# A change to a kernel

A Trainium2 kernel in raw Bass. Each change is traced through the code before it is run; then its result is given, and at the end why.

## The inputs

From the reference program:

~~~python
D_MODEL = 1024
BATCH = 1
SEQ = 512
DEPTH = 1
CHUNK = 64
POOL_GROUPS = 4
POOL_WINDOWS = (2, 4, 8, 16)
POOL_WIDTH = D_MODEL // 2
POOL_GROUP_DIM = POOL_WIDTH // POOL_GROUPS
SB_HEAD_DIM = 64
SB_HEADS = D_MODEL // 128
SB_WIDTH = SB_HEADS * SB_HEAD_DIM
SB_BLOCK = 128
MEM_LEN = 256
X_HEADS = 4
X_HEAD_DIM = D_MODEL // 16
X_WIDTH = X_HEADS * X_HEAD_DIM
N_BRANCHES = 3
D_FF = -(-8 * D_MODEL // (3 * 256)) * 256
RMS_EPS = 1e-6
IN_WIDTH = POOL_WIDTH + 3 * SB_WIDTH + X_WIDTH + N_BRANCHES * D_MODEL
DEPTH_2 = 2
N_MIXERS = 2
N_HGRN_LAYERS = (DEPTH_2 + 1) // 2
N_MLA_LAYERS = DEPTH_2 // 2
HGRN_EXPAND = 128
HGRN_HEADS = D_MODEL // HGRN_EXPAND
HGRN_VDIM = D_MODEL // HGRN_HEADS
HGRN_CHUNK = 64
MLA_HEADS = D_MODEL // 128
MLA_NOPE = 128
MLA_ROPE = 64
MLA_QK_HEAD = MLA_NOPE + MLA_ROPE
MLA_V_HEAD = 128
MLA_Q_LORA = D_MODEL // 4
MLA_KV_LORA = D_MODEL // 4
ROPE_THETA = 10000.0
Q_BLOCK = 128
D_FF_2 = 2816
FFN_CONV = 3
_drawn_inputs = setup_inputs
def setup_inputs(seed=0):
    out = dict(first_inputs(seed))
    for name, value in second_inputs(seed + 1).items():
        if name != "x":
            out[name + "_2"] = value
    return out
def setup_inputs(seed=0):
    import zlib
    import numpy as np
    out = dict(_drawn_inputs(seed))
    spreads = {}
    factors = {'pool_scale': 3.601,
     'norm_mem': 8.0,
     'norm_mix_post': 3.002,
     'norm_ffn_pre': 2.834,
     'norm_ffn_post': 4.221,
     'norm_mix_2': 5.392,
     'norm_ffn_2': 4.335,
     'hgrn_out_norm_2': 7.423,
     'mla_q_a_norm_2': 8.0,
     'mla_kv_a_norm_2': 8.0,
     'mla_q_norm_2': 8.0,
     'mla_k_norm_2': 8.0,
     'ffn_conv_b_2': 8.0}
    for name, (base, spread) in spreads.items():
        noise = np.random.default_rng([zlib.crc32(name.encode()), seed]).standard_normal(out[name].shape)
        drawn = base * np.exp(spread * noise) if base else spread * noise
        out[name] = __import__('jax').numpy.asarray(drawn.astype(out[name].dtype))
    for name, factor in factors.items():
        out[name] = (out[name] * factor).astype(out[name].dtype)
    return out
~~~

## The kernel

This version passes the check below. Parts that the changes do not touch are left out, as marked.

~~~python
from contextlib import ExitStack
import numpy as np
import concourse.bass as bass
from concourse import mybir
P = 128
S = 512
D = 1024
KD = D // P
M = 256
FF = 2816
NFF = FF // P
GROUPS = (12, NFF - 12)
# ... lines 13 to 15 left out
TILE = S
# ... lines 17 to 20 left out
WIDE = 3
# ... lines 22 to 52 left out
    def mark(self, *event):
        self.n += 1
        assert self.table.setdefault(event, self.n) == self.n, event
        return self.sem, 1
    def at(self, *event):
        return self.sem, self.table[event] if self.counted else 0
class NoInstruction:
    def then_inc(self, sem, by):
        return self
# ... lines 62 to 71 left out
    def wait_ge(self, sem, value):
        if self.real and self.met.get(id(sem), 0) < value:
            self.met[id(sem)] = value
            self.op.wait_ge(sem, value)
# ... lines 76 to 79 left out
class Memory:
# ... lines 81 to 93 left out
        self.ss = sb("sum_of_squares", TILE)
# ... lines 95 to 99 left out
        self.a_bank = ctx.enter_context(nc.psum_tensor("ps_attend", [P, 4 * 512], F32))
        self.T = Signal(sem("s_tensor_done"))
        self.A = Signal(sem("s_scalar_done"))
        self.V = Signal(sem("s_vector_done"))
# ... lines 104 to 117 left out
    def col(self, name, k=0, n=1):
        c = COL[name] + k
        return self.par[:, c:c + n]
    def gb(self, b, w=512, off=0):
        return self.g_bank[:, b * 512 + off:b * 512 + off + w]
    def ab(self, b, w=512, off=0):
        return self.a_bank[:, b * 512 + off:b * 512 + off + w]
    def bank(self, b, w=512):
        return self.gb(b, w) if b < 4 else self.ab(b - 4, w)
    def big_tile(self, k, n=1):
        return self.big[:, k * TILE:(k + n) * TILE]
    def high_tile(self, k):
        return self.bigr[:, k * TILE:(k + 1) * TILE]
    def sq_tile(self, k, width=TILE):
        return self.sq[:, k * TILE:k * TILE + width]
# ... lines 133 to 154 left out
def high_to(m, s, u):
    while s.unit <= min(u, m.n_units - 1):
        high(m, s)
# ... lines 158 to 162 left out
def products(m, t, out, base, pairs, start=True, stop=True):
    for n, (blk, xh, xl) in enumerate(pairs):
# ... lines 165 to 167 left out
        ins = t.op.matmul(out, m.wh[:, c:c + P], xl, start=False, stop=stop and n == len(pairs) - 1,
                          skip_group_check=True)
# ... lines 170 to 175 left out
        ins = products(m, t, out, base, pairs, start=q == 0, stop=q == 3)
# ... lines 177 to 187 left out
def tokens(ap, half):
    return ap[:, half[0] * HALF:(half[0] + 1) * HALF] if half else ap
def pe_wide(m, t, kb, events, xh, xl, bank=None, half=()):
    bank = bank or m.gb
# ... lines 192 to 194 left out
        ins = products(m, t, tokens(bank(b), half), base, [(kb, tokens(xh[:, sl], half), tokens(xl[:, sl], half))],
                       start=kb == 0 and half != (1,), stop=kb == KD - 1)
# ... lines 197 to 200 left out
def pe_sum_over_partitions(m, t, event, out, src):
    t.op.matmul(out, m.col("ones", 0, P), src, start=True, stop=True).then_inc(*m.T.mark(*event))
def act_rstd(m, s, event, out, ps, size):
    s.op.activation(out, ps, ACT.Ln, bias=m.col("eps"), scale=1.0 / size).then_inc(*m.A.mark(*event, "ln"))
# ... lines 205 to 208 left out
        ins = t.op.matmul(out, ones, x, start=n == 0, stop=n == 1, skip_group_check=True)
    ins.then_inc(*m.T.mark(*event))
def act_operand(m, s, stage, j, src, hi, gain, width=TILE):
    s.op.activation(hi, src, ACT.Identity, scale=gain).then_inc(*m.A.mark(stage, "high", j))
    act_square(m, s, stage, j, src, width)
def act_square(m, s, stage, j, src, width=TILE):
    if j == 0:
        s.op.activation(m.ss[:, 0:width], src, ACT.Square).then_inc(*m.A.mark(stage, "square", j))
        return
    if j > 2:
        s.wait_ge(*m.V.at(stage, "sum", j - 2))
    s.op.activation(m.sq_tile(j % 2, width), src, ACT.Square).then_inc(*m.A.mark(stage, "square", j))
# ... lines 221 to 224 left out
def dve_operand(m, v, stage, j, src, hi, lo, gain, width=TILE):
    dve_low(m, v, stage, j, src, hi, lo, gain)
    dve_square_sum(m, v, stage, j, width)
def dve_square_sum(m, v, stage, j, width=TILE):
    if j == 0:
        return
    v.wait_ge(*m.A.at(stage, "square", j))
    if j > 1:
        v.wait_ge(*m.V.at(stage, "sum", j - 1))
    v.op.tensor_tensor(m.ss[:, 0:width], m.ss[:, 0:width], m.sq_tile(j % 2, width), ALU.add)\
        .then_inc(*m.V.mark(stage, "sum", j))
# ... lines 236 to 240 left out
def pe_norm_start(m, t, stage, events):
    if stage == "hgrn":
        t.wait_ge(*m.A.at("ffn0out", "rstd", 1))
    for kb, half in pieces(stage):
        t.wait_ge(*low_done(m, stage, kb, half))
        if stage == "mla" and kb == 0:
            t.wait_ge(*m.V.at(stage, "residual", WIDE - 1))
        pe_wide(m, t, kb, events, m.nh, m.nl, half=half)
# ... lines 249 to 256 left out
def pe_total_of_squares(m, t, stage):
    for j in range(VECTOR_SUMS + 1, KD):
        t.wait_ge(*m.A.at(stage, "square", j))
        t.op.matmul(m.ab(3), m.col("ones", 0, P), square_place(m, j), start=j == VECTOR_SUMS + 1, stop=False,
                    skip_group_check=True)
    t.wait_ge(*m.V.at(stage, "sum", VECTOR_SUMS))
    t.op.matmul(m.ab(3), m.col("ones", 0, P), m.ss[:, :], start=False, stop=True, skip_group_check=True)\
        .then_inc(*m.T.mark(stage, "total"))
def pe_norm_total(m, t, stage):
    t.wait_ge(*m.V.at(stage, "sum", KD - 1))
    pe_sum_over_partitions(m, t, (stage, "total"), m.ab(3), m.ss[:, :])
def act_norm_start(m, s, stage, first):
    first = unit_of(m, *first)
    high_to(m, s, first + WIDE + (3 if stage == "ffn0" else 1))
    s.tables(LOGEXP)
    s.wait_ge(*m.T.at(stage, "total"))
# ... lines 273 to 276 left out
def dve_scaled(m, v, dst, ps, scale=1.0):
# ... lines 278 to 281 left out
def pe_keep_busy(m, t, bank, widths):
    for w in widths:
        t.op.matmul(bank[:, 0:w], m.col("ones", 0, P), m.col("levels", 0, w), start=True, stop=True)
def pe_first_busy(m, t):
    t.wait_ge(*m.V.at("first", "zeros"))
# ... lines 287 to 290 left out
        ins = t.op.transpose(bank[:, b * P:(b + 1) * P], src[:, b * P:(b + 1) * P], m.col("ident", 0, P))
# ... lines 292 to 299 left out
def pe_memory(m, t):
    pe_first_busy(m, t)
    t.wait_ge(m.s_gains, 16)
    for j in range(4):
        base = take_unit(m, t) if j else 0
        for kb in range(KD):
            if j == 0:
                t.wait_ge(*m.V.at("first", "low"))
# ... lines 308 to 315 left out
def pe_memory_total(m, t):
    t.wait_ge(*m.V.at("mem", "sum", KD - 1))
# ... lines 318 to 327 left out
def act_start(m, s):
# ... lines 329 to 333 left out
    def squares(stage):
        for j in range(KD):
            (src, _, _), _ = start_tile(m, stage, j)
            if stage == "in" and j == KD // 2:
                s.wait_ge(*m.V.at("mem", "sum", KD - 1))
            s.op.activation(start_square(m, stage, j), src, ACT.Square).then_inc(*m.A.mark(stage, "square", j))
    s.tables(LOGEXP)
    s.wait_ge(m.s_raw[0], 16)
    for half in range(2):
        sl = slice(half * UNIT // 2, (half + 1) * UNIT // 2)
        ins = s.op.activation(m.wh[:, sl], m.raw[:, sl], ACT.Copy)
        if half == 0:
            ins.then_inc(*m.A.mark("first", "high"))
# ... lines 347 to 358 left out
    s.wait_ge(*m.T.at("mem", "total"))
    act_rstd(m, s, ("mem", "rstd"), m.rstd2[:, 0:M], m.ab(2, M), D)
def dve_start(m, v):
# ... lines 362 to 370 left out
    def sums(stage, out):
        for j in range(1, KD):
            v.wait_ge(*m.A.at(stage, "square", j))
            if j > 1:
                v.wait_ge(*m.V.at(stage, "sum", j - 1))
            v.op.tensor_tensor(out, out if j > 1 else start_square(m, stage, 0), start_square(m, stage, j), ALU.add)\
                .then_inc(*m.V.mark(stage, "sum", j))
    v.op.memset(m.rstd[:, :], 0.0).then_inc(*m.V.mark("first", "zeros"))
    sl = slice(0, UNIT // 2)
    v.wait_ge(*m.A.at("first", "high"))
    v.op.tensor_tensor(m.wl[:, sl], m.raw[:, sl], m.wh[:, sl].bitcast(F32), ALU.subtract).then_inc(*m.V.mark("first", "low"))
# ... lines 382 to 409 left out
    src, dst = p, a
    for _ in range(g + 1):
        src, dst = dst, (b if dst is a else a)
    return p, a, b, src, dst
def pe_pool(m, t, g):
    bank = pool_bank(g)
    *_, src, _ = pool_tiles(m, g)
    t.wait_ge(*m.V.at("pool", "mixed", g))
    t.op.matmul(m.gb(bank), m.col("w_mix", g * P, P), src, start=True, stop=True).then_inc(*m.T.mark("pool", g))
# ... lines 419 to 422 left out
    s.op.activation(dst, m.gb(pool_bank(g)), ACT.Identity, scale=m.col("pool_scale", g))\
# ... lines 424 to 432 left out
def dve_pool(m, v, g, between):
# ... lines 434 to 438 left out
    elif g:
        v.wait_ge(*m.T.at("in", "total"))
    dve_scaled(m, v, p, m.gb(pool_bank(g))).then_inc(*m.V.mark("pool", "token", g))
    v.wait_ge(*m.V.at("pool", "token", g))
    src, dst = p, a
    for k in range(g + 1):
        w = 1 << k
        v.op.tensor_copy(dst[:, 0:w], src[:, 0:w])
        v.op.tensor_tensor(dst[:, w:S], src[:, w:S], src[:, 0:S - w], ALU.add).then_inc(*m.V.mark("pool", "sum", g, k))
        if k == 0:
            between()
        v.wait_ge(*m.V.at("pool", "sum", g, k))
        src, dst = dst, (b if dst is a else a)
# ... lines 452 to 454 left out
    v.op.scalar_tensor_tensor(out=src, in0=src, scalar=1.0 / (2 << g), in1=p, op0=ALU.mult, op1=ALU.subtract)\
        .then_inc(*m.V.mark("pool", "mixed", g))
# ... lines 457 to 459 left out
def pe_cross(m, t):
    keys, vals, xq, prob, pt = cross_tiles(m)
    def tile(tb, half):
        bank = pool_bank(tb + 1)
        if half == 0 and bank < 2:
            t.wait_ge(*m.V.at("cross", "q", bank))
# ... lines 466 to 468 left out
        pe_tile(m, t, event, m.gb(bank), m.nh, m.nl, (2 * half, 2 * half + 1))
    def scores(tb):
        if tb:
            t.wait_ge(*m.A.at("cross", "exp", tb - 1))
        for h in range(4):
            r, tile = 64 * (h % 2), h // 2
            ins = t.op.matmul(m.ab(h % 2, M, (h // 2) * M), xq[r:r + 64, tile * TILE + tb * P:tile * TILE + (tb + 1) * P],
                              keys[r:r + 64, tile * M:(tile + 1) * M], start=h < 2, stop=h >= 2, skip_group_check=True)
# ... lines 477 to 498 left out
    for j in range(2):
        for h in (2 * j, 2 * j + 1):
            k, r = (h % 2) * 2 + h // 2, 64 * (h % 2)
            for mb in range(2):
                ins = t.op.matmul(m.a_bank[r:r + 64, j * 512:(j + 1) * 512],
                                  vals[:, j * M + mb * P + r:j * M + mb * P + r + 64],
                                  pt[:, (2 * k + mb) * TILE:(2 * k + mb + 1) * TILE], start=mb == 0, stop=mb == 1,
                                  skip_group_check=True)
# ... lines 507 to 509 left out
    for u in range(2):
        base = take_unit(m, t)
        for k in range(4):
            j = 4 * u + k
            t.wait_ge(*m.V.at("cross", "low", 1))
            if u:
                t.wait_ge(*m.A.at("cross", "kept", j - 4))
# ... lines 517 to 519 left out
            products(m, t, kept_bank(m, k), base, pairs).then_inc(*(m.T.mark("cross", "kept", j) if k < 3 else
                                                            m.U.mark("cross", "kept", j)))
# ... lines 522 to 524 left out
def act_cross(m, s):
# ... lines 526 to 552 left out
    y = m.big_tile(0, KD)
    for u in range(2):
# ... lines 555 to 557 left out
        for k in range(4):
            j = 4 * u + k
            s.wait_ge(*(m.T.at("cross", "kept", j) if k < 3 else m.U.at("cross", "kept", j)))
            s.op.activation(y[:, j * TILE:(j + 1) * TILE], kept_bank(m, k), ACT.Copy).then_inc(*m.A.mark("cross", "kept", j))
# ... lines 562 to 600 left out
def stick_tiles(m):
    c = KD + 4
    lg = [m.big[:, c * TILE + n * ZW:c * TILE + (n + 1) * ZW] for n in range(2)]
    return m.big_tile(KD), m.big_tile(KD + 1), m.big_tile(KD + 2), m.big_tile(KD + 3), lg
# ... lines 605 to 618 left out
        ins = s.op.activation(stick_stacks(m, hh)[1][rows[0 if own else 1], :], q[rows[0], :], ACT.Copy)
# ... lines 620 to 625 left out
        ins = s.op.activation(stick_stacks(m, hh)[0][own, :], k[own, :], ACT.Copy)
# ... lines 627 to 642 left out
        ins = v.op.tensor_tensor(keys[other, :], k[own, :], keys[own, :].bitcast(F32), ALU.subtract)
# ... lines 644 to 648 left out
def pe_stick_scores(m, t, i, hh):
# ... lines 650 to 654 left out
    else:
        t.wait_ge(*m.A.at("cross", "kept", 7))
# ... lines 657 to 660 left out
    for kb in (0, 1, 3, 2):
        out, sl = zb[:, ZOFF[kb]:ZOFF[kb] + S - kb * P], slice(kb * P, (kb + 1) * P)
        t.op.matmul(out, keys[:, sl], queries[:, kb * P:S], start=kb != 3, stop=False, skip_group_check=True)
        t.op.matmul(out, keys[:, sl], m.ql[:, kb * P:S], start=False, stop=False, skip_group_check=True)
    for kb in range(TB):
        ins = t.op.matmul(zb[:, ZOFF[kb]:ZOFF[kb] + P], ident, mask, start=False, stop=False, skip_group_check=True)
    ins.then_inc(*m.T.mark("stick", "scores", i, hh))
def pe_stick_suffix(m, t, i, hh):
# ... lines 669 to 671 left out
    for x in stick_split(m):
        for kb in range(TB):
            for j in range(kb, TB):
                o = ZOFF[kb] + (j - kb) * P
                ins = t.op.matmul(zb[:, o:o + S - j * P], neg_tri if j == kb else neg_ones, x[:, ZOFF[j]:ZOFF[j] + S - j * P],
                                  start=False, stop=False, skip_group_check=True)
    ins.then_inc(*m.T.mark("stick", "suffix", i, hh))
def pe_stick_values(m, t, i):
# ... lines 680 to 682 left out
    for kb in range(TB):
        for hh in range(2):
            r, x = 64 * hh, lg[hh]
            ins = t.op.matmul(m.a_bank[r:r + 64, 3 * 512 + kb * P:4 * 512], vtok[:, kb * P + r:kb * P + r + 64],
                              x[:, ZOFF[kb]:ZOFF[kb] + S - kb * P], start=kb == 0, stop=kb == 3, skip_group_check=True)
# ... lines 688 to 691 left out
    for half in range(2):
# ... lines 693 to 704 left out
def pe_stick(m, t, i):
    vt = stick_tiles(m)[2]
    for n, name in enumerate(("q", "k", "v")):
        if i:
            t.wait_ge(*(m.V.at("stick", "pooled", i - 1, 0) if n == 2 else m.V.at("stick", f"gate{2 * n}", i - 1, 1)))
        elif n == 2:
            t.wait_ge(*m.A.at("cross", "kept", 6))
# ... lines 712 to 718 left out
    t.wait_ge(*(m.V.at("stick", "low", i - 1) if i else m.A.at("cross", "kept", 7)))
# ... lines 720 to 753 left out
def act_stick(m, s, i):
    vtok = stick_tiles(m)[3]
    keep = [m.rstd2, m.ss[:, :]]
    first = unit_of(m, "stick", "v", i) - 2
# ... lines 758 to 761 left out
    def gate2(half):
        s.wait_ge(*m.V.at("stick", "gate2", i, half))
        s.op.activation(m.sq_tile(half), m.sq_tile(half), ACT.Sigmoid).then_inc(*m.A.mark("stick", "gate2", i, half))
    high_to(m, s, first + (4 if i else 3))
# ... lines 766 to 769 left out
    high_to(m, s, first + 5)
# ... lines 771 to 774 left out
    high_to(m, s, first + 6)
# ... lines 776 to 780 left out
    high_to(m, s, first + 7)
    gate2(0)
    high_to(m, s, first + 8)
    act_stick_weights(m, s, i, 0)
    high_to(m, s, first + 9)
# ... lines 786 to 789 left out
    high_to(m, s, first + 10)
# ... lines 791 to 796 left out
def dve_stick(m, v, i):
# ... lines 798 to 800 left out
    keep = [m.rstd2, m.ss[:, :]]
    y = lambda half: m.big_tile(2 * i + half)
    def softplus(hh):
        v.wait_ge(*m.A.at("stick", "ln", i, hh))
        v.op.scalar_tensor_tensor(out=lg[hh], in0=zb, scalar=0.0, in1=lg[hh], op0=ALU.max, op1=ALU.add)\
# ... lines 806 to 811 left out
    def gate2(half):
        v.wait_ge(*m.U.at("stick", "gate2", i, half))
        dve_scaled(m, v, m.sq_tile(half), m.gb(1)).then_inc(*m.V.mark("stick", "gate2", i, half))
        v.wait_ge(*m.A.at("stick", "gate2", i, half))
        v.wait_ge(*m.A.at("cross", "kept", 7))
        v.op.tensor_tensor(y(half), y(half), m.sq_tile(half), ALU.mult).then_inc(*m.V.mark("stick", "gated", i, half))
    def pooled(half):
# ... lines 819 to 823 left out
        v.op.tensor_tensor(y(half), y(half), keep[half], ALU.add).then_inc(*m.V.mark("merged", 2 * i + half))
# ... lines 825 to 860 left out
def act_merge(m, s):
    for j in range(0, KD, 2):
        for n in range(2):
# ... lines 864 to 866 left out
            s.op.activation(m.sq_tile(n), m.sq_tile(n), ACT.Sigmoid).then_inc(*m.A.mark("merge", "gate", j + n))
# ... lines 868 to 870 left out
        for n in range(2):
            s.wait_ge(*m.V.at("merged", "all", j + n))
            s.op.activation(m.high_tile(j + n), m.big_tile(j + n), ACT.Copy).then_inc(*m.A.mark("merge", "high", j + n))
def dve_merge(m, v):
    for j in range(0, KD, 2):
        for n in range(2):
# ... lines 877 to 879 left out
            dve_scaled(m, v, m.sq_tile(n), m.gb(n)).then_inc(*m.V.mark("merge", "gate", j + n))
            if j == 0 and n == 0:
                dve_stick_low_out(m, v, 3)
        for n in range(2):
            y = m.big_tile(j + n)
            v.wait_ge(*(m.U if n else m.T).at("merge", "out", j + n))
            v.wait_ge(*m.A.at("merge", "gate", j + n))
            v.op.tensor_tensor(m.sq_tile(n), m.sq_tile(n), m.gb(2 + n), ALU.mult)\
# ... lines 888 to 890 left out
            v.op.tensor_tensor(y, y, m.sq_tile(n), ALU.add).then_inc(*m.V.mark("merged", "all", j + n))
# ... lines 892 to 894 left out
def mixed_bank(m, j):
    return m.ab(j) if j < WIDE else m.gb(j % 4)
def pe_project_mix(m, t):
    hi, lo = m.bigr[:, 0:8 * TILE], m.bigr[:, 8 * TILE:16 * TILE]
    for kb in range(KD):
        t.wait_ge(*m.V.at("merge", "low", kb))
        pe_wide(m, t, kb, [("mixed", j) for j in range(WIDE)], hi, lo, m.ab)
    for j in range(WIDE, KD - 1):
        t.wait_ge(*(m.V.at("merge", "gate", 2 + j) if 3 < j < 6 else m.V.at("merge", "gated", 7 if j == 3 else 6)))
        pe_tile(m, t, ("mixed", j), mixed_bank(m, j), hi, lo)
    base = take_unit(m, t)
    for half in range(2):
        t.wait_ge(*m.A.at("mixed", "kept", 0 if half else 3))
        for kb in range(KD):
            pair = (kb, tokens(m.high_tile(kb), (half,)), tokens(m.high_tile(8 + kb), (half,)))
            ins = products(m, t, last_mixed(m, half), base, [pair], start=kb == 0, stop=kb == KD - 1)
            if half and kb == 4:
                pe_half_total(m, t, "mixed", 0)
        ins.then_inc(*(m.U.mark("mixed", KD - 1) if half else m.T.mark("mixed", KD - 1, 0)))
    t.unit += 1
    pe_half_total(m, t, "mixed", 1)
def last_mixed(m, half):
    return tokens(m.ab(0) if half else m.gb(3), (half,))
def half_total(m, stage, half):
# ... lines 919 to 940 stand in the diff
    high_to(m, s, first + WIDE)
    for j in range(KD - 1):
        f = m.big_tile(j)
        high_to(m, s, first + SLOTS + j)
        if j == 0:
            s.wait_ge(*m.V.at("merge", "low", 7))
        s.wait_ge(*m.U.at("mixed", j))
        s.op.activation(f, mixed_bank(m, j), ACT.Copy).then_inc(*m.A.mark("mixed", "kept", j))
        s.wait_ge(*m.A.at("mixed", "kept", j))
        act_square(m, s, "mixed", j, f)
    s.wait_ge(*m.T.at("mixed", KD - 1, 0))
    act_half_square(m, s, "mixed", 0, last_mixed(m, 0))
    act_half_rstd(m, s, "mixed", 0)
    s.wait_ge(*m.U.at("mixed", KD - 1))
    act_half_square(m, s, "mixed", 1, last_mixed(m, 1))
# ... lines 956 to 964 stand in the diff
    late = fourth_unit(m, stage)
    for n, (j, half) in enumerate(pieces(stage)):
        src, hi, _ = residual_tile(m, j)
        s.wait_ge(*m.V.at(stage, "residual", j, *half))
        s.op.activation(tokens(hi, half), tokens(src, half), ACT.Identity, scale=m.col(gain, j))\
            .then_inc(*m.A.mark(*piece_event(stage, "high", j, half)))
        if n == 0 and stage == "ffn0":
            act_half_rstd(m, s, before, 1)
        if stage == "hgrn" and j >= GPSIMD_LOWS:
            s.op.activation(scaled_tile(m, j), src, ACT.Identity, scale=m.col(gain, j))\
                .then_inc(*m.A.mark(stage, "scaled", j))
        if stage == "hgrn" and half != (0,):
            s.op.activation(square_place(m, j), src, ACT.Square).then_inc(*m.A.mark(stage, "square", j))
        elif half != (0,) and j < 3:
            act_square(m, s, stage, j, src)
        if j == (4 if stage == "ffn0" else 2):
            high_to(m, s, late)
    if stage == "ffn0":
        for j in range(3, KD):
            act_square(m, s, stage, j, residual_tile(m, j)[0])
def dve_branch(m, v, before, stage, j, half, post_gain):
    h, f = tokens(residual_tile(m, j)[0], half), tokens(branch_tile(m, stage, j), half)
    for n in half or (0, 1):
        v.wait_ge(*m.A.at(before, "rstd", n))
    v.op.scalar_tensor_tensor(out=f, in0=f, scalar=m.col(post_gain, j), in1=tokens(m.rstd2, half), op0=ALU.mult,
                              op1=ALU.mult).then_inc(*m.V.mark(stage, "branch", j, *half))
    v.wait_ge(*m.V.at(stage, "branch", j, *half))
    v.op.tensor_tensor(h, h, f, ALU.add).then_inc(*m.V.mark(stage, "residual", j, *half))
def dve_last_branch(m, v, post_gain):
    j, h, f = KD - 1, residual_tile(m, KD - 1)[0], m.big_tile(KD - 1)
    for half in ((0,), (1,)):
        v.op.scalar_tensor_tensor(out=tokens(f, half), in0=last_mixed(m, *half), scalar=m.col(post_gain, j),
                                  in1=tokens(m.rstd2, half), op0=ALU.mult, op1=ALU.mult)\
            .then_inc(*m.V.mark("ffn0", "branch", j, *half))
    v.wait_ge(*m.V.at("ffn0", "branch", j, 1))
    v.op.tensor_tensor(h, h, f, ALU.add).then_inc(*m.V.mark("ffn0", "residual", j))
def dve_post_norm(m, v, before, stage, post_gain, gain):
    todo = pieces(stage)
    def low(j, half):
        if stage == "hgrn" and j >= GPSIMD_LOWS:
            return
        src, hi, lo = (tokens(x, half) for x in residual_tile(m, j))
# ... lines 1007 to 1009 left out
    if stage == "ffn0":
        low(*todo[0])
    for n, (j, half) in enumerate(todo):
        if stage == "ffn0" and n == 0:
            continue
        if stage == "ffn0" and j == KD - 1:
# ... lines 1016 to 1018 left out
        if n > (stage == "ffn0"):
            low(*todo[n - 1])
    low(*todo[-1])
    if stage == "ffn0":
        dve_unit_low(m, v, fourth_unit(m, stage))
    if stage == "hgrn":
        for j in range(1, VECTOR_SUMS + 1):
            v.wait_ge(*m.A.at(stage, "square", j))
            if j > 1:
                v.wait_ge(*m.V.at(stage, "sum", j - 1))
            v.op.tensor_tensor(m.ss[:, :], m.ss[:, :], square_place(m, j), ALU.add).then_inc(*m.V.mark(stage, "sum", j))
    else:
        for j in range(1, KD):
            dve_square_sum(m, v, stage, j)
def fourth_unit(m, stage):
    return unit_of(m, *(("ffn0", "up", 0, 0, 0) if stage == "ffn0" else ("hgrn", "f", 0))) + WIDE
def units_by_vector(m):
    return fourth_unit(m, "ffn0"), fourth_unit(m, "hgrn") - 1, unit_of(m, "mla", "values", 1, TB - 1)
# ... lines 1037 to 1041 left out
def ffn_first(n, g, idx, half):
    return g == 0 and 2 * idx + half < WIDE
# ... lines 1044 to 1047 left out
def ffn_y(m, n, idx, half):
    return m.ab(2 * (idx % 2) + half) if n else m.big_tile(8 + 2 * (idx % 2) + half)
def ffn_gate(m, idx):
    return m.big_tile(8 + 2 * (idx % 2))
def ffn_product(m, n, idx):
    return ffn_y(m, n, idx, 1) if n else ffn_gate(m, idx)
def pe_down_bank_free(m, t, n, g, b):
    stage, count = f"ffn{n}", GROUPS[g]
# ... lines 1056 to 1059 left out
    elif g:
        t.wait_ge(*m.A.at(stage, "kept", 0, b))
    else:
        t.wait_ge(*m.A.at(stage, "rstd"))
def pe_ffn(m, t, n):
    stage = f"ffn{n}"
    pe_norm_start(m, t, stage, [(stage, "up", 0, k // 2, k % 2) for k in range(WIDE)])
    for g, count in enumerate(GROUPS):
        for idx in range(count):
            for half in range(2):
# ... lines 1070 to 1076 left out
                elif g and n == 0:
                    t.wait_ge(*m.A.at(stage, "kept", 0, b))
# ... lines 1079 to 1089 left out
        for quad in quads:
            for idx in range(2):
                t.wait_ge(*m.V.at(stage, "low", g, idx))
                for b in quad:
                    if idx == 0:
                        pe_down_bank_free(m, t, n, g, b)
                    ins = products(m, t, m.bank(b), bases[idx], [(b, *ffn_operand(m, idx))], start=idx == 0, stop=False)
# ... lines 1097 to 1099 left out
        for idx in range(2, count - 2):
            base = take_unit(m, t)
            t.wait_ge(*m.V.at(stage, "low", g, idx))
            for b in range(KD):
                ins = products(m, t, m.bank(b), base, [(b, *ffn_operand(m, idx))], start=False, stop=False)
# ... lines 1105 to 1108 left out
        if n:
            for b in range(KD):
                ins = products(m, t, m.bank(b), bases[0], [(b, *ffn_operand(m, count - 2))], start=False, stop=False)
            ins.then_inc(*m.U.mark(stage, "down", g, count - 2))
        for b in range(KD):
            if not n:
                ins = products(m, t, m.bank(b), bases[0], [(b, *ffn_operand(m, count - 2))], start=False, stop=False)
                if b == KD - 1:
                    ins.then_inc(*m.U.mark(stage, "down", g, count - 2))
            products(m, t, m.bank(b), bases[1], [(b, *ffn_operand(m, count - 1))], start=False)\
# ... lines 1119 to 1122 left out
def act_ffn(m, s, n):
    stage = f"ffn{n}"
# ... lines 1125 to 1128 left out
    for g, count in enumerate(GROUPS):
        s.tables(SILU)
        for idx in range(count):
            for half in range(2):
                y, c = ffn_y(m, n, idx, half), 22 * half + tile0 + idx
                s.wait_ge(*m.V.at(stage, "scaled", g, idx, half))
                if n:
# ... lines 1136 to 1139 left out
                    s.op.activation(y, m.sq_tile(half), ACT.Identity, bias=m.col(f"conv_b{n - 1}", c),
                                    scale=m.col(f"conv_w{n - 1}", 88 + c)).then_inc(*m.A.mark(stage, "tap2", g, idx, half))
                high_to(m, s, unit_of(m, stage, "up", g, idx, half) + SLOTS)
                if half == 0:
                    if n:
                        s.wait_ge(*m.V.at(stage, "tap0", g, idx, half))
                    s.op.activation(ffn_gate(m, idx), y, ACT.Silu).then_inc(*m.A.mark(stage, "silu", g, idx))
            s.wait_ge(*m.V.at(stage, "product", g, idx))
            if g:
                s.wait_ge(*ffn_out(m, stage, 0, KD - 1))
            s.op.activation(m.high_tile(idx), ffn_product(m, n, idx), ACT.Copy).then_inc(*m.A.mark(stage, "high", g, idx))
        if g:
            s.tables(LOGEXP)
        last = unit_of(m, stage, "out", g, KD - 1)
        if n == 1 and g == 0:
            high_to(m, s, last - 3)
            act_rope(m, s)
        high_to(m, s, last + (SLOTS - 1 if n else SLOTS - 2))
        for j in range(KD):
            if n == 0 and g == 0:
                s.wait_ge(*ffn_out(m, stage, g, j))
                s.op.activation(m.big_tile(j), m.bank(j), ACT.Copy).then_inc(*m.A.mark(stage, "kept", g, j))
# ... lines 1162 to 1173 stand in the diff
                act_operand(m, s, "mla", j, h, hi, m.col("g_mix2_1", j))
        tile0 += count
    if n == 0:
        for half in range(2):
            act_half_rstd(m, s, "ffn0out", half)
def dve_ffn(m, v, n):
    stage = f"ffn{n}"
    if n == 0:
        dve_raw_bounds(m, v)
    v.wait_ge(*m.A.at(stage, "rstd"))
    tile0 = 0
    for g, count in enumerate(GROUPS):
        for idx in range(count):
            x = ffn_product(m, n, idx)
            if n == 0 and g == 0 and idx == 1:
                dve_lower_bounds(m, v)
            for half in range(2):
                y, u, c = ffn_y(m, n, idx, half), m.sq_tile(half), 22 * half + tile0 + idx
                v.wait_ge(*m.U.at(stage, "up", g, idx, half))
                dve_scaled(m, v, u if n else y, ffn_bank(m, n, g, idx, half))\
                    .then_inc(*m.V.mark(stage, "scaled", g, idx, half))
                if n:
                    w = lambda tap: m.col(f"conv_w{n - 1}", 44 * tap + c)
                    v.wait_ge(*m.A.at(stage, "tap2", g, idx, half))
                    v.op.scalar_tensor_tensor(out=y[:, 1:S], in0=u[:, 0:S - 1], scalar=w(1), in1=y[:, 1:S], op0=ALU.mult,
                                              op1=ALU.add).then_inc(*m.V.mark(stage, "tap1", g, idx, half))
                    v.wait_ge(*m.V.at(stage, "tap1", g, idx, half))
                    v.op.scalar_tensor_tensor(out=y[:, 2:S], in0=u[:, 0:S - 2], scalar=w(0), in1=y[:, 2:S], op0=ALU.mult,
                                              op1=ALU.add).then_inc(*m.V.mark(stage, "tap0", g, idx, half))
# ... lines 1203 to 1210 left out
        for j in range(KD):
            f, (h, _, _) = m.big_tile(j), residual_tile(m, j)
            if n == 0 and g:
                out = branch_tile(m, "hgrn", j)
                v.wait_ge(*ffn_out(m, stage, g, j))
                v.wait_ge(*m.A.at(stage, "kept", 0, KD - 1))
                if j < KD - 1:
                    v.op.tensor_tensor(out, f, m.bank(j), ALU.add).then_inc(*m.V.mark(stage, "kept", g, j))
                    if j:
                        dve_square_sum(m, v, stage + "out", j - 1)
                else:
                    dve_last_kept(m, v)
            elif n == 1 and g:
                dve_residual(m, v, "mla", j, m.bank(j), ffn_out(m, stage, g, j), "g_mix2_1")
            elif n:
                v.wait_ge(*ffn_out(m, stage, g, j))
                if g:
                    v.wait_ge(*m.V.at(stage, "residual", 0, KD - 1))
                v.op.tensor_tensor(h, h, m.bank(j), ALU.add).then_inc(*m.V.mark(stage, "residual", g, j))
        tile0 += count
def dve_last_kept(m, v):
    f, ps = m.big_tile(KD - 1), m.bank(KD - 1)
# ... lines 1233 to 1250 stand in the diff
    v.op.tensor_tensor(h, h, ps, ALU.add).then_inc(*m.V.mark(stage, "residual", j))
    for k in ((j - 1,) if j < KD - 1 else (j - 1, j)):
        if k >= 0:
            src, hi, lo = residual_tile(m, k)
            dve_operand(m, v, stage, k, src, hi, lo, m.col(gain, k))
def pe_fourth_tile(m, t, stage, tile, quarters):
    begun = quarters[0] > 0
    base = take_unit(m, t, 0 if begun else WIDE)
    pairs = [(kb, m.high_tile(tile + kb), m.high_tile(tile + 8 + kb)) for q in quarters for kb in (2 * q, 2 * q + 1)]
    ins = products(m, t, m.gb(3), base, pairs, start=not begun, stop=begun)
    if begun:
        ins.then_inc(*m.U.mark(stage, "projected", WIDE))
        t.unit += 1
def pe_project_out(m, t, stage, rest):
    for j in range(WIDE + 1, KD):
        t.wait_ge(*m.V.at(stage, "residual", j - 4))
        pe_tile(m, t, (stage, "projected", j), m.gb(j % 4), *rest)
    for j in (4, 5, 6):
        t.wait_ge(*m.V.at(stage, "residual", j))
def act_project_out(m, s, stage, gain):
    first = unit_of(m, stage, "projected", 0)
    for j in range(KD):
        high_to(m, s, first + max(j + 3, 4))
# ... lines 1274 to 1282 left out
def dve_lower_bounds(m, v):
# ... lines 1284 to 1291 left out
    v.op.tensor_scalar(oml, lb, -1.0, 1.0, ALU.mult, ALU.add).then_inc(*m.V.mark("bounds"))
# ... lines 1293 to 1296 left out
class Head:
    def __init__(self, m, i=0):
        t, n = m.big_tile, i % 2
# ... lines 1300 to 1304 left out
        places = [t(17), m.sq_tile(0), m.sq_tile(1), m.col("w_mix", 0, S)]
# ... lines 1306 to 1325 left out
def pe_attend(m, t, i):
    x = Head(m, i)
    bank = out_bank(m, i)
# ... lines 1329 to 1332 left out
    t.wait_ge(*m.V.at("hgrn", "kept", i, LAST))
    for c in range(TB):
        t.op.matmul(bank[:, c * P:(c + 1) * P], x.vtok[:, c * P:(c + 1) * P], x.diag[:, c * P:(c + 1) * P], start=c == 0,
                    stop=False, skip_group_check=True)
    for c, a, b in ((0, 0, 384), (1, 384, 640), (2, 640, 768)):
        ins = t.op.matmul(bank[:, (c + 1) * P:(c + 1) * P + b - a], x.vtok[:, c * P:(c + 1) * P], x.cross[:, a:b], start=False,
                          stop=c == 2, skip_group_check=True)
# ... lines 1340 to 1342 left out
def pe_finish(m, t, i):
    hi, lo, ones = head_squares(m)
    if i:
        t.wait_ge(*m.A.at("hgrn", "cross", i))
    if i == KD - 1:
        t.wait_ge(*m.A.at("hgrn", "head_square", i))
        pe_sum_over_partitions(m, t, ("hgrn", "total", i), m.ab(1), m.ss[:, :])
    else:
        t.wait_ge(*m.A.at("hgrn", "ones"))
        t.wait_ge(*m.V.at("hgrn", "square_low", i))
        pe_split_sum(m, t, ("hgrn", "total", i), m.ab(1), ones, (hi, lo))
def pe_pairs(m, t, left, right, event, bank, w):
    n = max(w, 32)
    for c in range(0, S, P):
        for o in range(0, P, n if w < 32 else 2 * n):
            rows = slice(c + o, c + o + n)
            cols = rows if w < 32 else slice(c + o + n, c + o + 2 * n)
            ins = t.op.matmul(m.ab(bank)[o:o + n, cols], left[:, rows], right[:, cols], start=c == 0, stop=c == S - P,
                              skip_group_check=True)
    ins.then_inc(*m.T.mark(*event))
def pe_level(m, t, i, n):
    x = Head(m, i).xs[n]
    t.wait_ge(*m.V.at("hgrn", "factors", i, n))
    if n > 1:
        t.wait_ge(*m.V.at("hgrn", "kept", i, n - 2))
# ... lines 1368 to 1372 left out
def pe_across(m, t, i):
# ... lines 1374 to 1380 left out
    for kk, qq, out, first in ((kb[:, 0:P], qf[:, P:2 * P], 0, 1), (x.k0, qf[:, 2 * P:3 * P], 128, 0),
                               (x.k0, x.q3, 256, 0), (kb[:, P:2 * P], qf[:, 2 * P:3 * P], 384, 0),
                               (kb[:, P:2 * P], x.q3, 512, 1), (kb[:, 2 * P:3 * P], qf[:, 3 * P:4 * P], 640, 0)):
        ins = t.op.matmul(m.ab(1, P, out), kk, qq, start=bool(first), stop=False, skip_group_check=True)
    ins.then_inc(*m.T.mark("hgrn", "cross", i))
def pe_head(m, t, i):
# ... lines 1387 to 1391 left out
        pe_tile(m, t, ("hgrn", "f", i + 1), f_bank(m, i + 1), m.nh, m.nl)
    def q_tile(quarters):
        t.wait_ge(*(m.A.at("hgrn", "o", i - 1) if i else m.V.at("hgrn", "q", 0)))
        pe_tile(m, t, ("hgrn", "q", i + 1), m.gb(1), m.nh, m.nl, quarters)
# ... lines 1396 to 1398 left out
        pe_tile(m, t, ("hgrn", "g", i), m.gb(3), m.nh, m.nl, quarters)
    def v_tile(quarters):
        t.wait_ge(*m.A.at("hgrn", "vtok", i))
        pe_tile(m, t, ("hgrn", "v", i + 1), m.gb(2), m.nh, m.nl, quarters)
# ... lines 1403 to 1443 left out
    for n in range(4, len(LEVELS)):
# ... lines 1445 to 1452 left out
        if i == 0 and n in (4, 6):
            pe_keep_busy(m, t, m.gb(0), (512, 512) if n == 4 else (512, 512, 512))
def pe_project_step(m, t, kb):
# ... lines 1456 to 1459 left out
    pe_wide(m, t, kb, [("ffn1", "projected", j) for j in range(WIDE)], m.bigr[:, 0:8 * TILE], m.bigr[:, 8 * TILE:16 * TILE])
# ... lines 1461 to 1473 left out
def act_attend(m, s, i):
    x = Head(m, i)
    s.wait_ge(*m.T.at("hgrn", "out", i))
    if i:
        s.wait_ge(*m.T.at("hgrn", "total", i - 1))
        s.wait_ge(*m.V.at("hgrn", "low_out", i - 1))
    s.op.activation(m.ss[:, :], out_bank(m, i), ACT.Square).then_inc(*m.A.mark("hgrn", "head_square", i))
    s.op.activation(x.o, out_bank(m, i), ACT.Copy).then_inc(*m.A.mark("hgrn", "o", i))
    if i < KD - 1:
        s.wait_ge(*m.A.at("hgrn", "head_square", i))
        s.op.activation(head_squares(m)[0], m.ss[:, :], ACT.Copy).then_inc(*m.A.mark("hgrn", "square_high", i))
def act_head_rstd(m, s, i):
    s.tables(LOGEXP)
    s.wait_ge(*m.T.at("hgrn", "total", i))
# ... lines 1488 to 1492 left out
    s.op.activation(m.high_tile(i), Head(m).o, ACT.Copy).then_inc(*m.A.mark("hgrn", "high_out", i))
# ... lines 1494 to 1514 left out
    s.op.activation(tile, tile, ACT.Silu).then_inc(*m.A.mark("hgrn", what, i))
def act_head(m, s, i):
# ... lines 1517 to 1519 left out
    if last:
        high_to(m, s, u + WIDE)
# ... lines 1522 to 1553 left out
    high_to(m, s, u + 5 if not last else u + WIDE + 1)
# ... lines 1555 to 1557 left out
def act_recurrence(m, s):
    x = Head(m)
    act_norm_start(m, s, "hgrn", ("hgrn", "f", 0))
    s.op.activation(head_squares(m)[2], m.col("ones", 0, P), ACT.Copy).then_inc(*m.A.mark("hgrn", "ones"))
# ... lines 1562 to 1578 left out
    before = level_before(i, n, 4)
# ... lines 1580 to 1582 left out
    v.op.tensor_tensor(x1, g1, mid, ALU.subtract).then_inc(*m.V.mark("hgrn", "distances", i, n))
# ... lines 1584 to 1589 left out
    v.op.tensor_tensor(xs, xs, left_and_right(x.pair, w), ALU.mult).then_inc(*m.V.mark("hgrn", "factors", i, n))
def dve_keep_level(m, v, i, n):
# ... lines 1592 to 1596 left out
    v.wait_ge(*(m.V.at("hgrn", "kept", i, n - 1) if n else m.V.at("hgrn", "kept_own", i)))
    dve_wait_only(m, v)
    v.op.copy_predicated(part(Head(m).diag), mask, part(m.ab(level_bank(n)))).then_inc(*m.V.mark("hgrn", "kept", i, n))
def dve_wait_only(m, v):
    v.op.tensor_copy(m.small[:, 48:49], m.small[:, 16:17])
def dve_forget(m, v, i):
    x = Head(m, i)
    v.wait_ge(*m.A.at("hgrn", "f", i))
    v.op.tensor_scalar(x.tmp, x.tmp, m.small[:, 32 + i:33 + i], m.small[:, 16 + i:17 + i], ALU.mult, ALU.add)\
# ... lines 1606 to 1609 left out
    v.op.tensor_scalar(x.key, x.tmp, -1.0, 1.0, ALU.mult, ALU.add).then_inc(*m.V.mark("hgrn", "key", i))
    v.op.tensor_scalar(x.tmp, x.tmp, 2.0 ** -63, None, ALU.max).then_inc(*m.V.mark("hgrn", "forget", i))
def dve_cum(m, v, i):
# ... lines 1613 to 1616 left out
    v.op.tensor_tensor_scan(x.cum, m.col("scan_keep", 0, S), x.tmp, 0.0, ALU.mult, ALU.add)\
# ... lines 1618 to 1648 left out
    v.op.tensor_tensor(x.o, x.o, x.sg, ALU.mult).then_inc(*m.V.mark("hgrn", "gated", i))
# ... lines 1650 to 1656 left out
    v.op.tensor_tensor(x.qf, x.qs, x.eg, ALU.mult).then_inc(*m.V.mark("hgrn", "qf", i))
    v.wait_ge(*m.A.at("hgrn", "to_end", i))
    v.op.tensor_tensor(x.kb, x.kb, x.key, ALU.mult).then_inc(*m.V.mark("hgrn", "decayed", i))
# ... lines 1660 to 1663 left out
def dve_head_square_low(m, v, i):
    hi, lo, _ = head_squares(m)
    v.wait_ge(*m.A.at("hgrn", "square_high", i))
    if i:
        v.wait_ge(*m.T.at("hgrn", "total", i - 1))
    v.op.tensor_tensor(lo, m.ss[:, :], hi.bitcast(F32), ALU.subtract).then_inc(*m.V.mark("hgrn", "square_low", i))
# ... lines 1670 to 1685 left out
    v.op.tensor_tensor(blocks(x.kb), end, blocks(x.cum), ALU.subtract).then_inc(*m.V.mark("hgrn", "to_end", i))
# ... lines 1687 to 1746 left out
def dve_rope(m, v):
# ... lines 1748 to 1772 left out
    v.op.tensor_scalar(cos, cos, -2.0, 1.0, ALU.mult, ALU.add).then_inc(*m.V.mark("rope"))
# ... lines 1774 to 1796 left out
def pe_latent(m, t):
    x = Latent(m)
    def total(j, bank, src):
# ... lines 1800 to 1808 left out
def act_latent_rstd(m, s, j, out, bank):
    s.wait_ge(*m.T.at("mla", "total_in", j))
    s.op.activation(out, m.ab(bank), ACT.Ln, bias=m.col("eps2"), scale=1.0 / 256).then_inc(*m.A.mark("mla", "ln_in", j))
    s.wait_ge(*m.A.at("mla", "ln_in", j))
    s.op.activation(out, out, ACT.Exp, scale=-0.5).then_inc(*m.A.mark("mla", "rstd_in", j))
def act_latent(m, s):
    x = Latent(m)
    first = unit_of(m, "mla", "in", 0)
    high_to(m, s, first + WIDE + 1)
    s.tables(LOGEXP)
    def square(j):
        s.wait_ge(*m.U.at("mla", "in", j))
        s.op.activation(x.squares[j], m.gb(j), ACT.Square).then_inc(*m.A.mark("mla", "square_in", j))
# ... lines 1822 to 1827 left out
    s.wait_ge(*m.T.at("mla", "total"))
# ... lines 1829 to 1840 left out
    s.op.activation(x.krsq[R64, :], x.kr[R64, :], ACT.Square).then_inc(*m.A.mark("mla", "square_kr"))
    s.op.activation(x.ident, m.col("ident", 0, P), ACT.Copy)
    s.op.activation(x.mask, m.col("mla_mask", 0, P), ACT.Copy).then_inc(*m.A.mark("mla", "matrices"))
def dve_latent(m, v):
    x = Latent(m)
    def first_square(j):
        v.wait_ge(*m.A.at("mla", "square_in", j))
        v.wait_ge(*m.V.at("mla", "sum", KD - 1))
        v.op.scalar_tensor_tensor(out=x.squares[j], in0=m.ss[:, :], scalar=EPS * 256 / D, in1=x.squares[j], op0=ALU.mult,
                                  op1=ALU.add).then_inc(*m.V.mark("mla", "sum_in", j))
# ... lines 1851 to 1908 left out
def act_front(m, s, h):
    x = Latent(m, h)
    for name in front_order(h):
        s.wait_ge(*m.U.at("mla", "front", name, h))
        if name == "k":
            if h:
                s.wait_ge(*m.T.at("mla", "total_k", h - 1))
            s.op.activation(x.sqk, m.gb(2), ACT.Square).then_inc(*m.A.mark("mla", "square_k", h))
        elif name == "q":
            if h:
                s.wait_ge(*m.T.at("mla", "total_q", h - 1))
            s.op.activation(x.sqq, m.gb(0), ACT.Square).then_inc(*m.A.mark("mla", "square_q", h))
# ... lines 1921 to 1923 left out
        else:
            if h:
                s.wait_ge(*m.V.at("mla", "sum_q", h - 1))
            s.op.activation(x.sqr[R128, :], m.gb(1)[R128, :], ACT.Square).then_inc(*m.A.mark("mla", "square_r", h))
def dve_front(m, v, h):
    x = Latent(m, h)
    def sum_k():
        v.wait_ge(*m.A.at("mla", "square_k", h))
        v.wait_ge(*m.A.at("mla", "square_kr"))
        v.op.tensor_tensor(x.sqk[R64, :], x.sqk[R64, :], x.krsq[R64, :], ALU.add).then_inc(*m.V.mark("mla", "sum_k", h))
# ... lines 1934 to 1941 left out
    v.op.tensor_tensor(x.sqq[R128, :], x.sqq[R128, :], x.sqr[R128, :], ALU.add).then_inc(*m.V.mark("mla", "sum_q", h))
# ... lines 1943 to 1968 left out
    s.op.activation(x.rq, m.gb(0, TB), ACT.Ln, bias=m.col("eps192")).then_inc(*m.A.mark("mla", "ln_q", h))
# ... lines 1970 to 2000 left out
    for n, (src, (hi, lo)) in enumerate(((x.kn, x.k_parts), (x.krn, x.kr_parts))):
        v.wait_ge(*m.A.at("mla", "k_high", h, n))
        v.op.tensor_tensor(lo, src, hi.bitcast(F32), ALU.subtract).then_inc(*m.V.mark("mla", "k_low", h, n))
def pe_values(m, t, half, blocks):
    x = Latent(m)
    base = take_unit(m, t)
    for tb in blocks:
        bank = m.ab(tb)
# ... lines 2009 to 2050 left out
        ins = t.op.matmul(m.ab(0, P, SOFF[qb] + qb * P), x.ident, x.mask, start=False, stop=True, skip_group_check=True)
# ... lines 2052 to 2080 left out
        ins = v.op.tensor_scalar(x.probs[qb], x.probs[qb], sm[:, qb:qb + 1], None, ALU.mult)
# ... lines 2082 to 2096 left out
def pe_out(m, t, h):
    x = Latent(m)
    t.wait_ge(*m.A.at("mla", "pt", h))
    t.wait_ge(*(m.V.at("mla", "kept", h - 1) if h else m.A.at("mla", "values", 1, TB - 1)))
    for kb in range(TB):
        w = S - kb * P
        ins = t.op.matmul(m.ab(3, w, kb * P), x.values[4 * (h // 4) + kb][:, h % 4 * P:(h % 4 + 1) * P], x.pt[:, ZOFF[kb]:ZOFF[kb] + w],
                          start=kb == 0, stop=kb == 3, skip_group_check=True)
    ins.then_inc(*m.T.mark("mla", "out", h))
def act_keep(m, s, h):
    s.wait_ge(*m.T.at("mla", "out", h))
    s.op.activation(m.high_tile(8 + h), m.ab(3), ACT.Copy).then_inc(*m.A.mark("mla", "kept", h))
def dve_keep(m, v, h):
    v.wait_ge(*m.A.at("mla", "kept", h))
    v.op.tensor_tensor(m.high_tile(16 + h), m.ab(3), m.high_tile(8 + h).bitcast(F32), ALU.subtract)\
        .then_inc(*m.V.mark("mla", "kept", h))
def pe_latent_step(m, t, kb):
    t.wait_ge(*m.V.at("mla", "kept", kb))
# ... lines 2115 to 2287 left out
def sync_program(m, q):
    q.op.dma_start(m.par[:, 0:FIRST_COLS], m.dram_par[:, 0:FIRST_COLS]).then_inc(m.s_gains, 16)
    for u in range(m.n_units):
        j, w = u % SLOTS, UNIT_S if short_unit(m, u) else UNIT
        short, k = unit_source(m, u)
        src = m.w_short if short else m.w_full
# ... lines 2294 to 2306 left out
        if u == SLOTS + WIDE + 2:
            q.op.dma_start(m.par[:, FIRST_COLS:NCOL], m.dram_par[:, FIRST_COLS:NCOL]).then_inc(m.s_par, 16)
            q.op.dma_start(m.big_tile(18).bitcast(I32), m.dram_pos).then_inc(m.s_pos, 16)
# ... lines 2310 to 2345 left out
    hgrn = w["hgrn_w_in_2"][0]
# ... lines 2347 to 2356 left out
    before = len(full)
# ... lines 2358 to 2421 left out
        m.n_units, m.before = n_full + N_SHORT, before
# ... lines 2423 to 2454 left out
    full, short, before = weight_units(w)
# ... lines 2456 to 2468 left out
~~~

## The check

Each version is built for the chip and then run in the instruction-level simulator with its race detector on. The run must end, and the outputs must be finite and agree with the reference within bounds. A version can fail by a data race, a semaphore race, a deadlock, NaN or inf, wrong values, a read of memory that it has not written, or a refusal by the build. The simulator fills memory that was never written with NaN and refuses most reads of bytes that still belong to an earlier tile.

## Change 1, to the kernel above

~~~diff
--- before.py
+++ after.py
@@ -919,22 +919,31 @@
     if stage == "mixed":
         return tokens(m.ab(2) if half else m.ab(3), (half,))
     return tokens(m.gb(2) if half else m.gb(0), (half,))
+def first_alone(stage):
+    return KD - 1 if stage == "mixed" else KD - 2
+def last_squares(m):
+    return m.sq_tile(1)
 def pe_half_total(m, t, stage, half):
-    t.wait_ge(*m.V.at(stage, "sum", KD - 1, half))
-    pe_sum_over_partitions(m, t, (stage, "total", half), half_total(m, stage, half), tokens(m.ss[:, :], (half,)))
+    out, ones, first = half_total(m, stage, half), m.col("ones", 0, P), first_alone(stage)
+    t.wait_ge(*m.V.at(stage, "sum", first - 1))
+    t.op.matmul(out, ones, tokens(m.ss[:, :], (half,)), start=True, stop=False, skip_group_check=True)
+    for j in range(first, KD):
+        if j < KD - 1:
+            t.wait_ge(*m.A.at(stage, "square", j))
+            src = m.sq_tile(j % 2)
+        else:
+            t.wait_ge(*m.A.at(stage, "square", j, half))
+            src = last_squares(m)
+        ins = t.op.matmul(out, ones, tokens(src, (half,)), start=False, stop=j == KD - 1, skip_group_check=True)
+    ins.then_inc(*m.T.mark(stage, "total", half))
 def act_half_square(m, s, stage, half, src):
     if half == 0:
         s.wait_ge(*m.V.at(stage, "sum", KD - 3))
-    s.op.activation(tokens(m.sq_tile(1), (half,)), src, ACT.Square).then_inc(*m.A.mark(stage, "square", KD - 1, half))
+    s.op.activation(tokens(last_squares(m), (half,)), src, ACT.Square).then_inc(*m.A.mark(stage, "square", KD - 1, half))
 def act_half_rstd(m, s, stage, half):
     s.tables(LOGEXP)
     s.wait_ge(*m.T.at(stage, "total", half))
     act_rstd(m, s, (stage, "rstd", half), tokens(m.rstd2, (half,)), half_total(m, stage, half), D)
-def dve_half_sum(m, v, stage, half):
-    out = tokens(m.ss[:, :], (half,))
-    v.wait_ge(*m.A.at(stage, "square", KD - 1, half))
-    v.wait_ge(*m.V.at(stage, "sum", KD - 2))
-    v.op.tensor_tensor(out, out, tokens(m.sq_tile(1), (half,)), ALU.add).then_inc(*m.V.mark(stage, "sum", KD - 1, half))
 def act_project_mix(m, s):
     first = unit_of(m, "mixed", 0)
     s.tables(LOGEXP)
@@ -956,9 +965,7 @@
 def dve_project_mix(m, v):
     for j in range(KD - 1):
         dve_square_sum(m, v, "mixed", j)
-    dve_half_sum(m, v, "mixed", 0)
     dve_branch(m, v, "mixed", "ffn0", 0, (0,), "g_mix_post")
-    dve_half_sum(m, v, "mixed", 1)
 def branch_tile(m, stage, j):
     return m.bank(j) if stage == "hgrn" and j >= WIDE else m.big_tile(j)
 def act_post_norm(m, s, before, stage, gain):
@@ -1162,12 +1169,12 @@
             elif n == 0 and j < KD - 1:
                 s.wait_ge(*m.V.at(stage, "kept", g, j))
                 act_square(m, s, stage + "out", j, branch_tile(m, "hgrn", j))
+                if j == 4:
+                    high_to(m, s, fourth_unit(m, "hgrn") - 1)
             elif n == 0:
                 for half in range(2):
                     s.wait_ge(*m.V.at(stage, "kept", g, j, half))
                     act_half_square(m, s, stage + "out", half, tokens(m.bank(j), (half,)))
-                    if half == 0:
-                        high_to(m, s, fourth_unit(m, "hgrn") - 1)
             elif n == 1 and g:
                 h, hi, _ = residual_tile(m, j)
                 s.wait_ge(*m.V.at("mla", "residual", j))
@@ -1233,18 +1240,12 @@
     for half in range(2):
         out = tokens(ps, (half,))
         v.op.tensor_tensor(out, tokens(f, (half,)), out, ALU.add).then_inc(*m.V.mark("ffn0", "kept", 1, KD - 1, half))
-        if half == 0:
-            dve_square_sum(m, v, "ffn0out", KD - 2)
-            dve_half_sum(m, v, "ffn0out", 0)
-    dve_half_sum(m, v, "ffn0out", 1)
     dve_unit_low(m, v, fourth_unit(m, "hgrn") - 1)
 def pe_post_ffn(m, t):
-    t.wait_ge(*m.V.at("ffn0", "kept", 1, 1))
-    pe_keep_busy(m, t, m.gb(1), (512, 256))
+    t.wait_ge(*m.V.at("ffn0", "kept", 1, 2))
     pe_half_total(m, t, "ffn0out", 0)
-    pe_keep_busy(m, t, m.gb(1), (128,))
     pe_half_total(m, t, "ffn0out", 1)
-    pe_keep_busy(m, t, m.gb(1), (512, 512, 256))
+    pe_keep_busy(m, t, m.gb(1), (512, 512))
 def dve_residual(m, v, stage, j, ps, out, gain):
     h, _, _ = residual_tile(m, j)
     v.wait_ge(*out)
~~~

### Trace

1. The hunks in order.
- 919a: new `first_alone` (7 for "mixed", 6 for "ffn0out") and `last_squares` (`m.sq_tile(1)`).
- 919b: `pe_half_total` becomes an accumulation group over `m.ss` and `m.sq`. It waits on V "sum" `first - 1` and on A "square". Banks: ab(3)/ab(2) for "mixed", gb(0)/gb(2) for "ffn0out".
- 919c: `act_half_square` takes the new name for the same bytes; `dve_half_sum` is removed.
- 956: both `dve_half_sum` calls leave `dve_project_mix`.
- 1162: `high_to(fourth_unit("hgrn") - 1)` moves from after half-square 0 to after `act_square` j=4.
- 1233: `dve_last_kept` loses sum 6 and both half sums.
- `pe_post_ffn`: the wait moves from ("kept",1,1) to ("kept",1,2); two keep-busy calls go and the last is shortened.

2. Are all waited events still marked? For "mixed", TensorE waits on V sum 6, marked by `dve_square_sum` in `range(KD - 1)`, and on A ("square",7,half), marked by `act_half_square`. For "ffn0out" it waits on V sum 5: `dve_ffn` calls `dve_square_sum(..., j - 1)` for j=1..6, which marks sums 1..5. A square 6 comes from `act_square` at j=6. The removed marks are ffn0out sum 6 and (sum,7,half) of both stages. `act_square` waits on sum j-2, at most 4; `act_half_square` waits on `KD - 3` = 5. No printed line asks for a removed mark.

3. Contents, "mixed". `m.ss` holds square 0 plus sums 1..6, and the loop `range(7, 8)` adds square 7 from `sq_tile(1)`. That is eight terms. `sq_tile(1)` last held square 5, read by V sum 5, and `s.wait_ge(*m.V.at(stage, "sum", KD - 3))` closes that overwrite for half 0 and, by sequencer order, for half 1.

4. Contents, "ffn0out". `m.ss` holds squares 0..5. j=6 reads `sq_tile(0)`, written after `s.wait_ge` on sum 4, behind TensorE's wait on A square 6. j=7 reads `sq_tile(1)`, columns 0:256 or 256:512, behind A ("square",7,half). Again eight terms. The operands are SBUF for both inputs and PSUM for the output, 256 columns, inside one bank.

5. Written-bits. Each group opens with `start=True`. The Trainium skill, "PSUM — Partial Sum Buffer", states that this clears the bits of the whole bank, so a second open group in that bank would be damaged. In `pe_project_mix` total 0 goes to ab(3) while the open group is `last_mixed(m, 1)` in ab(0). Total 1 goes to ab(2). For ffn0out the banks gb(0) and gb(2) each carry one group of three matmuls with nothing between them.

6. The first matmul now starts earlier. Is its bank free of other engines?
- ab(2), mixed tile 2: ScalarE's copy precedes square 6, which V sum 6 waited for, and TensorE waits on sum 6.
- gb(0), ffn0out: V read `m.bank(0)` at kept 0. `branch_tile` for j<3 is `big_tile(j)`, so ScalarE's squares 0..2 read SBUF. The wait ("kept",1,2) lies after kept 0.
- gb(2): V read it at kept 2, covered by the new wait and by sum 5.
- gb(1), keep-busy: V read it at kept 1, also covered.
- gb(3) and ab(0..3) hold branch tiles 3..7 and are not written here.
No collision follows from the printed lines. The earlier user of ab(3) lies in left-out lines.

7. Removed waits on VectorE, ffn0out. The old half sums made V wait for A square (7,half). In `dve_last_kept` V writes both halves of `m.bank(7)` = ab(3) back to back, as before: the old wait sat between them only through `dve_half_sum(..., 0)`. That point needs care.
- Old order: V kept half 0; sum 6; `v.wait_ge(A square 7, 0)`; half sum 0; V kept half 1.
- So V's read and write of ab(3)[256:512] came after ScalarE had finished reading ab(3)[0:256].
- ScalarE's read of half 1 then waited on ("kept",1,7,1).
The two engines were never in that bank together, so "as before" above is wrong.

8. New order on bank ab(3). V issues `tensor_tensor(out, tokens(f, (half,)), out, ALU.add)` for half 0 and then for half 1 with no wait between. ScalarE does `s.wait_ge(*m.V.at(stage, "kept", g, j, half))` for half 0 and then `act_half_square` reads `tokens(m.bank(j), (0,))`, all 128 partitions, columns 0:256. Its other wait is sum 5, which V marks before kept (7,0). Does anything order this read against V's half 1 instruction on columns 256:512?
- ScalarE has seen V only up to kept (7,0).
- V's latest A wait before half 1 is `m.A.at(stage, "square", 5)` from sum 5; `("kept", 0, KD - 1)` is older.
- The `high_to` at j=4 comes earlier on ScalarE and cannot wait for anything V does later without a cycle through ("kept",1,5).
Neither direction has an edge. The same page states that two engines on one bank and quadrant collide even at disjoint columns, and that the guard must be by bank, not by address. TILE is 512 fp32, one 2 KiB bank, so both halves share it. ScalarE's read and V's read-modify-write of ab(3) are unordered.

9. Timing of that pair. V's half 1 add starts right after half 0 completes, which is the moment the semaphore releases ScalarE, provided square 6 is done. Square 6 waits for kept 6 and runs during V's sum 5 and half 0. The old `high_to` sat after the half 0 square and did not separate the two either. The two accesses are released by the same event, so overlap is likely as well as unordered.

10. Later writers of the newly read buffers. TensorE now reads `m.sq` in the totals. For ffn0out, `act_ffn` ends with `act_half_rstd` for both halves, which waits on T total, so ScalarE's later squares follow. For "mixed", `act_post_norm` at n=0 calls `act_half_rstd(m, s, before, 1)` before `act_square` of "ffn0" j=0 writes `m.ss` and j=1 writes `sq_tile(1)`. Piece 0 and its order come from `pieces`, which is left out; the rstd call stands ahead of the squares in the loop body.

11. "mixed" without the half sums. `dve_branch` j=0 waits on A rstd 0, which follows total 0. `dve_last_branch` reads gb(3) and ab(0) after earlier branches waited on rstd 0 and 1, so ScalarE's half squares are done. TensorE's wait on square (7,0) needs only T ("mixed",7,0), already issued: no cycle.

12. The moved `high_to`. `high` is left out, so its waits cannot be traced. It asks for unit `fourth_unit - 1`; earlier `high_to(last + SLOTS - 2)` has run, and all down matmuls were issued by TensorE without dependence on squares 5..7. A cycle is not shown by the printed lines.

13. Weighing. Sums, marks, written-bits and the totals' banks close. One fault remains: with `dve_half_sum(m, v, "ffn0out", 0)` went the only wait that kept VectorE's half 1 write of ab(3) apart from ScalarE's half 0 square in the same bank. The missing edge exists on every schedule. The bytes are disjoint, so a detector that compares addresses alone would let it through, which leaves some chance of a pass. The forecast is a PSUM bank conflict at the end of "ffn0".

Verdict before the run: it fails with a data race (chance of passing: 30 in 100).

### Result

The version failed with a data race.

~~~text
PsumBankConflict: PSUM bank conflict (core 0): Activation READ(ps_attend) and the earlier DVE WRITE(ps_attend) both use PSUM bank 7, partitions 0-31, and nothing orders them: the earlier instruction is DVE instruction #391 and engine Activation is only synchronized with DVE instructions through #390.
Prior Instruction I-5279 : DVE TensorTensor out=[dt.float32@ps_attend_set+1792:[[2048, 128], [1, 256]]] in=[dt.float32@scratch_set+3840:[[10240, 128], [1, 256]], dt.float32@ps_attend_set+1792:[[2048, 128], [1, 256]]] op=AluOpType.add  update:S[s_vector_done]++1
Current Instruction I-2703 : ACT Activation wait:S[s_vector_done]>=348 out=[dt.float32@squares_set+512:[[1024, 128], [1, 256]]] in=[dt.float32@ps_attend_set+1536:[[2048, 128], [1, 256]], 0, 1, 0] func=ActivationFunctionType.Square  update:S[s_scalar_done]++1
~~~

## Trying a fix

Step 8 of the trace names this fault. PSUM bank 7 is `ab(3)`; offset 1792 is VectorE's half 1 add, DVE #391, and offset 1536 is ScalarE's half 0 square, whose wait for 348 covers DVE only through #390. ScalarE must wait for `kept` of half 1.

~~~diff
--- before.py
+++ after.py
@@ -1174,5 +1174,5 @@
             elif n == 0:
                 for half in range(2):
-                    s.wait_ge(*m.V.at(stage, "kept", g, j, half))
+                    s.wait_ge(*m.V.at(stage, "kept", g, j, 1))
                     act_half_square(m, s, stage + "out", half, tokens(m.bank(j), (half,)))
             elif n == 1 and g:
~~~

Both half squares now follow VectorE's last write of `ab(3)` in `dve_last_kept`. VectorE reaches that write without waiting for either square, so the patched wait closes no cycle. No mark is added or removed. The remaining risk is a second fault that this one hid: the moved `high_to` or a later user of `m.sq` in left-out lines. The printed waits on `rstd` cover the visible later users, so a pass is likely. Chance of passing: 82 in 100.

The patched version passed the check.

The pass confirms the missing edge: with both half squares behind `kept` of half 1, the check accepts `ab(3)`; nothing was run on a chip. The patch cures the fault, and the half sums stay removed. Given up is the start of the half 0 square before the half 1 add. "ScalarE must wait" is too strong: with ScalarE's wait on `kept` of half 0 left as it was, a VectorE wait on the half 0 square before its second add would also order the pair.

## Why change 1 failed

In the passing kernel, `dve_half_sum(m, v, "ffn0out", 0)` stood between the two adds, and its wait on `square` of half 0 held the second add back. The Trainium skill, "PSUM — Partial Sum Buffer", asks for order per bank and quadrant, even on disjoint columns. By that page, a chip on which the two accesses overlap would raise a collision error, and the reader could get wrong data (not run).

The trace in hindsight. Step 8 decided it, naming the reported pair. Step 7's "back to back, as before" was false and was corrected there. Step 8's "cannot wait for anything V does later without a cycle through ("kept",1,5)" is false. Kept 5, sum 4 and kept 6 need nothing ScalarE issues after that `high_to`; the cycle runs through sum 5, which waits on square 5. The finding stands. Step 11's "needs only T ("mixed",7,0)" leaves out the wait on V sum `KD - 3` in `act_half_square`; that sum precedes sum 6, which TensorE has already waited for, so it adds no cycle. The result settles step 13's doubt: the detector compares banks, not addresses alone. Steps 6, 10 and 12 rested on left-out lines; the patched version showed no fault there. The overlap in step 9 was not measured.

To carry over. When a change deletes a helper call, list the waits it carried and check whether one of them was the only order between two engines on the same bytes or in one PSUM bank and quadrant. Disjoint columns of one bank and quadrant still need an order between engines.
